# A change to a kernel

A Trainium2 kernel in raw Bass. Each change is traced through the code before it is run; then its result is given, and at the end why.

## The inputs

From the reference program:

~~~python
D_MODEL = 2048
BATCH = 1
SEQ = 256
DEPTH = 2
HEAD_DIM = 128
N_SB_HEADS = D_MODEL // (2 * HEAD_DIM)
N_FOX_HEADS = D_MODEL // (2 * HEAD_DIM)
SB_WIDTH = N_SB_HEADS * HEAD_DIM
FOX_WIDTH = N_FOX_HEADS * HEAD_DIM
IN_WIDTH = 3 * SB_WIDTH + 3 * FOX_WIDTH + N_FOX_HEADS
N_MLA_HEADS = 16
Q_LORA_RANK = 512
KV_LORA_RANK = 512
QK_NOPE_DIM = 128
QK_ROPE_DIM = 64
QK_HEAD_DIM = QK_NOPE_DIM + QK_ROPE_DIM
V_HEAD_DIM = 128
DOWN_WIDTH = Q_LORA_RANK + KV_LORA_RANK + QK_ROPE_DIM
D_FF = 4 * D_MODEL
BLOCK_Q = 128
ROPE_THETA = 10000.0
EPS = 1e-6
FORGET_BIAS_CENTER = 3.0
N_EVEN = (DEPTH + 1) // 2
N_ODD = DEPTH // 2
kernel_name = "hybrid_stickbreak_fox_mla_sqrelu"
_drawn_inputs = setup_inputs
def setup_inputs(seed: int = 0) -> dict:
    key = jax.random.key(seed)
    ks = jax.random.split(key, 24)
    def dense(k, shape, fan_in):
        return jax.random.normal(k, shape, jnp.float32) * (fan_in ** -0.5)
    def gain(k, shape):
        return 1.0 + 0.02 * jax.random.normal(k, shape, jnp.float32)
    x = jax.random.normal(ks[0], (BATCH, SEQ, D_MODEL), jnp.float32)
    offsets = jax.random.randint(ks[1], (BATCH, 1), 0, 2048, dtype=jnp.int32)
    positions = offsets + jnp.arange(SEQ, dtype=jnp.int32)[None, :]
    return {
        "x": x,
        "positions": positions,
        "ln_mix_g": gain(ks[2], (DEPTH, D_MODEL)),
        "ln_mlp_g": gain(ks[3], (DEPTH, D_MODEL)),
        "sf_w_in": dense(ks[4], (N_EVEN, D_MODEL, IN_WIDTH), D_MODEL),
        "sf_b_f": FORGET_BIAS_CENTER + 0.1 * jax.random.normal(ks[5], (N_EVEN, N_FOX_HEADS), jnp.float32),
        "fox_q_g": gain(ks[6], (N_EVEN, HEAD_DIM)),
        "fox_k_g": gain(ks[7], (N_EVEN, HEAD_DIM)),
        "sf_w_o": dense(ks[8], (N_EVEN, SB_WIDTH + FOX_WIDTH, D_MODEL), SB_WIDTH + FOX_WIDTH),
        "mla_w_down": dense(ks[9], (N_ODD, D_MODEL, DOWN_WIDTH), D_MODEL),
        "mla_q_a_g": gain(ks[10], (N_ODD, Q_LORA_RANK)),
        "mla_kv_a_g": gain(ks[11], (N_ODD, KV_LORA_RANK)),
        "mla_w_uq": dense(ks[12], (N_ODD, Q_LORA_RANK, N_MLA_HEADS * QK_HEAD_DIM), Q_LORA_RANK),
        "mla_w_ukv": dense(ks[13], (N_ODD, KV_LORA_RANK, N_MLA_HEADS * (QK_NOPE_DIM + V_HEAD_DIM)), KV_LORA_RANK),
        "mla_q_g": gain(ks[14], (N_ODD, QK_HEAD_DIM)),
        "mla_k_g": gain(ks[15], (N_ODD, QK_HEAD_DIM)),
        "mla_w_o": dense(ks[16], (N_ODD, N_MLA_HEADS * V_HEAD_DIM, D_MODEL), N_MLA_HEADS * V_HEAD_DIM),
        "mlp_w_up": dense(ks[17], (DEPTH, D_MODEL, D_FF), D_MODEL),
        "mlp_w_down": dense(ks[18], (DEPTH, D_FF, D_MODEL), D_FF),
    }
def setup_inputs(seed=0):
    import zlib
    import numpy as np
    out = dict(_drawn_inputs(seed))
    spreads = {}
    factors = {'ln_mix_g': 3.981,
     'sf_b_f': 40.848,
     'fox_q_g': 8.0,
     'fox_k_g': 8.0,
     'mla_q_a_g': 8.0,
     'mla_kv_a_g': 8.0,
     'mla_q_g': 8.0,
     'mla_k_g': 8.0}
    for name, (base, spread) in spreads.items():
        noise = np.random.default_rng([zlib.crc32(name.encode()), seed]).standard_normal(out[name].shape)
        drawn = base * np.exp(spread * noise) if base else spread * noise
        out[name] = __import__('jax').numpy.asarray(drawn.astype(out[name].dtype))
    for name, factor in factors.items():
        out[name] = (out[name] * factor).astype(out[name].dtype)
    return out
~~~

## The kernel

This version passes the check below. Parts that the changes do not touch are left out, as marked.

~~~python
from contextlib import ExitStack
import math
import numpy as np
import concourse.bass as bass
from concourse import mybir
F32 = mybir.dt.float32
F32R = mybir.dt.float32r
I32 = mybir.dt.int32
ALU = mybir.AluOpType
ACT = mybir.ActivationFunctionType
AX_X = mybir.AxisListType.X
P = 128
T = 256
TT = T // P
D = 2048
KT = D // P
HD = 128
# ... lines 18 to 21 left out
NOPE, ROPE = 128, 64
# ... lines 23 to 29 left out
N = 512
AHEAD = 4
# ... lines 32 to 40 left out
        for j, what in enumerate("qkv"):
# ... lines 42 to 54 left out
MLP_PIECES = NB * 64
P_MIX0 = 0
P_MLP0 = 2 * sum(len(c[2]) for c in MIX0)
P_MIX1 = P_MLP0 + MLP_PIECES
P_MLP1 = P_MIX1 + 2 * sum(len(c[2]) for c in MIX1)
# ... lines 60 to 62 left out
    for _, _, loads in chunks:
        for _, kts, _, _, width in loads:
# ... lines 65 to 72 left out
    for name, _, loads in chunks:
# ... lines 74 to 80 left out
def plan_steps():
    plan = {}
# ... lines 83 to 107 left out
    at(AT1["ukv0"] + 1, ("turn_c", 2), ("turn_c", 3))
    for g in range(8):
# ... lines 110 to 112 left out
        if g < 7:
            at(b[1] + 1, ("turn", k))
            at(b[1] + 2, ("turn", q))
            at(b[1] + 3, ("turn", ropes))
        else:
            at(b[1] + 1, ("turn", k), ("turn", q))
            at(b[1] + 2, ("turn", ropes))
        if g < 6:
            at(b[2] + 1, ("scores", h))
            at(b[2] + 2, ("scores", h + 1))
            at(b[2] + 3, ("probs", h))
            at(b[3], ("out", h), ("probs", h + 1))
            at(b[3] + 1, ("out", h + 1))
    o = AT1["o0"]
    at(o, ("scores", 28))
    at(o + 1, ("scores", 29))
    at(o + 2, ("probs", 28))
    at(o + 3, ("out", 28), ("probs", 29), ("scores", 30))
    at(o + 4, ("out", 29), ("probs", 30), ("scores", 31))
    at(o + 5, ("out", 30), ("probs", 31))
    at(o + 6, ("out", 31))
    for at_, chunks in ((AT0, MIX0), (AT1, MIX1)):
        for name, kind, loads in chunks:
            if kind == "rows":
                at(at_[name] + 2 * len(loads) - 1, ("rows", name))
# ... lines 138 to 143 stand in the diff
    return STEPS.get(n, [])
def build(nc, x, positions, ln_mix_g, ln_mlp_g, sf_w_in, sf_b_f, fox_q_g, fox_k_g, sf_w_o,
          mla_w_down, mla_q_a_g, mla_kv_a_g, mla_w_uq, mla_w_ukv, mla_q_g, mla_k_g, mla_w_o,
          mlp_w_up, mlp_w_down, out):
    matrices = {"w_in": sf_w_in[0], "w_o": sf_w_o[0], "w_down": mla_w_down[0], "w_ukv": mla_w_ukv[0],
                "w_uq": mla_w_uq[0], "mla_w_o": mla_w_o[0]}
    with ExitStack() as ctx:
        def sb(name, shape, dt=F32):
            return ctx.enter_context(nc.sbuf_tensor(name, shape, dt))
        def sem(name):
            return ctx.enter_context(nc.semaphore(name))
        xT = sb("xT", [P, KT, T])
        h = sb("h", [P, KT, 2, T], F32R)
        a = sb("a", [P, KT, 2, T], F32R)
        raw = sb("raw", [P, SLOTS, 4 * N])
        halves = sb("halves", [P, SLOTS, 2, 2 * N], F32R)
        nat = sb("nat", [P, 2, TT, N])
# ... lines 161 to 164 left out
        ones = sb("ones", [P, P])
# ... lines 166 to 172 left out
        rope_g = sb("rope_g", [P, 2, ROPE])
# ... lines 174 to 179 left out
        rope_c = sb("rope_c", [P, 2, TT, ROPE])
        rope_s = sb("rope_s", [P, 2, TT, ROPE])
        kpe_ss = sb("kpe_ss", [P, TT])
        st = sb("st", [P, 4, 8])
# ... lines 184 to 194 left out
        rT1 = mix[:, 2048:3072].rearrange("p (b w t) -> p b w t", b=2, w=2)
        kv_tok = mix[:, 3072:6144].rearrange("p (b s h w n) -> p b s h w n", b=3, s=TT, h=2, w=2)
        q_tok = mix[:, 6144:6912].rearrange("p (s h n) -> p s h n", s=TT, h=2)
        k_tok = mix[:, 6912:7424].rearrange("p (s h n) -> p s h n", s=TT, h=2)
        q_rot = mix[:, 7424:7936].rearrange("p (w s h n) -> p w s h n", w=2, s=TT, h=2)
        k_rot = mix[:, 7936:8192].rearrange("p (s h n) -> p s h n", s=TT, h=2)
        narrow_t = nat[:, 0, 0]
        sq_tok = nat[:, 0].rearrange("p s n -> p (s n)")[:, 0:4 * QKD].rearrange("p (m n) -> p m n", m=4)
        vec_rows = nat[0:76, 0, 0, 0:P]
        decay = side[:].rearrange("p (b s) t -> p b s t", b=2)
        kpe = side[:, 0].rearrange("p (s n) -> p s n", s=TT)
        kpe_r = side[:, 1].rearrange("p (s n) -> p s n", s=TT)
        kpe_t = side[:, 2].rearrange("p (s n) -> p s n", s=TT)
        r2 = heads[:, 0, 0:T]
        nacc = heads[:, 1, 0:T]
# ... lines 210 to 214 left out
        s_buf = nat[:, 0].rearrange("p s (k t) -> p (s k) t", t=T)
        y_buf = nat[:, 1].rearrange("p s (k t) -> p (s k) t", t=T)
        zm, e0, sp, w_t = (lambda b: heads[:, b], heads[:, 2], lambda b: heads[:, 3 + b], lambda b: heads[:, 5 + b])
# ... lines 218 to 224 stand in the diff
        hi_done, lo_done = sem("hi_done"), sem("lo_done")
        pieces_used = sem("pieces_used")
        r_ready = sem("r_ready")
        rows_read, cols_read = sem("rows_read"), sem("cols_read")
# ... lines 229 to 244 left out
        normed = sem("normed")
        trig_args, trig_done, rope_ready = sem("trig_args"), sem("trig_done"), sem("rope_ready")
        logf_in, logf_abs, logf_ln, logf_ready = sem("logf_in"), sem("logf_abs"), sem("logf_ln"), sem("logf_ready")
        turned, turn_read = sem("turned"), sem("turn_read")
        c_turned, c_hi, c_ready = sem("c_turned"), sem("c_hi"), sem("c_ready")
        q_scaled, q_roped = sem("q_scaled"), sem("q_roped")
        pool_step = sem("pool_step")
        scores_done, scores_read = sem("scores_done"), sem("scores_read")
        decay_ready = sem("decay_ready")
        max_ready = sem("max_ready")
        exp_done = sem("exp_done")
        probs_ready = sem("probs_ready")
        probs_turned, probs_read, probs_t = sem("probs_turned"), sem("probs_read"), sem("probs_t")
        out_done, out_hi, out_ready = sem("out_done"), sem("out_hi"), sem("out_ready")
        act_step, dve_step = sem("act_step"), sem("dve_step")
        x_final, out_turned, out_stored = sem("x_final"), sem("out_turned"), sem("out_stored")
        out_read, out_read_v = sem("out_read"), sem("out_read_v")
        block = ctx.enter_context(nc.Block())
        def flat(kts, width):
            return kts * width
        def narrow(n):
            return shape_of(n)[1] in (NHG, ROPE)
        def raw_piece(n):
# ... lines 268 to 270 left out
            return piece.rearrange("p (k n) -> p k n", k=kts) if narrow(n) else piece
# ... lines 272 to 275 left out
        def half_piece(n, which):
            kts, width = shape_of(n)
            if narrow(n):
                return narrow_piece(n)[:, :, which]
            return halves[:, n % SLOTS, which, 0:flat(kts, width)]
        gain_rows = [(ln_mix_g.rearrange("l (k p) -> (l k) p", p=P), 0, 32),
# ... lines 282 to 284 left out
                     (fox_q_g, 64, 1), (fox_k_g, 65, 1), (mla_q_g[:, 0:NOPE], 74, 1), (mla_k_g[:, 0:NOPE], 75, 1)]
        @block.sync
        def _(sp_):
# ... lines 288 to 336 left out
        def _(pool):
            made = [0]
            def own(ins):
                made[0] += 1
                ins.then_inc(const_step, 1)
                pool.wait_ge(const_step, made[0])
            own(pool.memset(ident[:], 0.0))
            pool.affine_select(out=ident[:], in_=ident[:], compare_op=ALU.not_equal, fill=1.0, base=0,
                               pattern=[[-1, P]], channel_multiplier=1).then_inc(consts, 1)
            own(pool.memset(ones[:], 1.0))
            pool.memset(ones_gt[:, 0:P], 1.0)
            own(pool.memset(sb_mask[:], 0.0))
            own(pool.memset(sm_mask[:], 0.0))
            pool.affine_select(out=tri_ge[:], in_=ones[:], compare_op=ALU.is_ge, fill=0.0, base=0,
                               pattern=[[-1, P]], channel_multiplier=1)
            pool.affine_select(out=tri_le[:], in_=ones[:], compare_op=ALU.is_ge, fill=0.0, base=0,
                               pattern=[[1, P]], channel_multiplier=-1)
            pool.affine_select(out=ones_gt[:, P:2 * P], in_=ones[:], compare_op=ALU.is_gt, fill=0.0, base=0,
# ... lines 355 to 362 left out
            for n in range(NHG):
                if n >= 2:
                    pool.wait_ge(scores_done, NHG + n - 1)
                for tt in range(TT):
                    ins = pool.tensor_scalar(decay[:, n % 2, tt], tri_le[:], log_f[:, tt, n:n + 1], None, ALU.mult)
                ins.then_inc(decay_ready, 1)
            pool.wait_ge(rope_ready, 1)
            step = [0]
            def mine(ins):
                step[0] += 1
                ins.then_inc(pool_step, 1)
                pool.wait_ge(pool_step, step[0])
            for g in range(8):
                pool.wait_ge(q_scaled, g + 1)
                for tt in range(TT):
                    q = q_tok[:, tt, :, NOPE:QKD]
                    cs = rope_c[:, 0, tt].unsqueeze(1).broadcast_to([P, 2, ROPE])
                    s1 = rope_s[:, 0, tt, 0:HALF].unsqueeze(1).broadcast_to([P, 2, HALF])
                    s2 = rope_s[:, 0, tt, HALF:ROPE].unsqueeze(1).broadcast_to([P, 2, HALF])
                    pool.tensor_tensor(q_rot[:, 0, tt], q, cs, ALU.mult)
                    pool.tensor_tensor(q_rot[:, 1, tt, :, 0:HALF], q[:, :, HALF:ROPE], s1, ALU.mult)
                    ins = pool.tensor_tensor(q_rot[:, 1, tt, :, HALF:ROPE], q[:, :, 0:HALF], s2, ALU.mult)
                mine(ins)
                pool.tensor_tensor(q_rot[:, 0], q_rot[:, 0], q_rot[:, 1], ALU.add).then_inc(q_roped, 1)
                pool.wait_ge(q_roped, g + 1)
        @block.scalar
        def _(act):
            own_steps = [0]
            def own(ins):
                own_steps[0] += 1
                ins.then_inc(act_step, 1)
                act.wait_ge(act_step, own_steps[0])
            def split_hi(n, extra=0):
                if n % 2 == 0:
                    act.wait_ge(raw_loaded[(n // 2) % SLOTS], 16 * (n // 2 // SLOTS + 1) + 16 // (2 * SLOTS) * extra)
                if n >= SLOTS:
                    act.wait_ge(pieces_used, n - SLOTS + 1 + extra)
                nc.scalar.copy(half_piece(n, 0), raw_piece(n)).then_inc(hi_done, 1)
            powers = [0]
            def power(m):
                powers[0] += 1
                act.wait_ge(rows_stat, powers[0])
                own(nc.scalar.activation(st[:, 3, 0:m], st[:, 1, 0:m], ACT.Ln))
                nc.scalar.activation(st[:, 2, 0:m], st[:, 3, 0:m], ACT.Exp, scale=-0.5).then_inc(rows_ln, 1)
            ys = [0]
            def round_y(dst):
                ys[0] += 1
                act.wait_ge(y_done, ys[0])
                nc.scalar.copy(dst, y_buf).then_inc(y_hi, 1)
# ... lines 412 to 416 left out
            for c in range(4):
                act.wait_ge(x_turned, c + 1)
                nc.scalar.copy(xT[:, 4 * c:4 * c + 4, 0:P], psum[:, 2 * c].rearrange("p (k t) -> p k t", k=4))\
# ... lines 420 to 444 left out
            def narrow_copy(name, last_piece, no):
                act.wait_ge(pieces_used, last_piece + 1)
                width = shape_of(last_piece)[1]
                nc.scalar.copy(narrow_t[0:2 * width], psum[0:2 * width, 2 * (no % 2)]).then_inc(narrow_out, 1)
            def rows(name, last_piece, no):
# ... lines 450 to 497 left out
            def turn(t):
                act.wait_ge(turned, t + 1)
                if t < 16:
                    g, what, half = t // 4, (t % 4) // 2, t % 2
# ... lines 502 to 504 left out
                else:
                    g, what = (t - 16) // 3, (t - 16) % 3
                    dst = (kT1, qT1, rT1)[what][:, g % 2]
                    scale = (gains[:, 75:76], q_gain[:, 1:2], None)[what]
                    ins = evict(dst, TURN.rearrange("p (h t) -> p h t", h=2), scale)
                ins.then_inc(turn_read, 1)
            def turn_c(n):
                act.wait_ge(c_turned, n + 1)
                for i in range(2):
                    k = 2 * n + i
                    col = (70 if n < 2 else 66) + k % 4
                    ins = nc.scalar.activation(latent_tile(k)[:, 0], psum[:, 7 - n % 2, i * T:(i + 1) * T], ACT.Copy,
                                               scale=gains[:, col:col + 1])
                ins.then_inc(c_hi, 1)
            def scores(n):
                b = n % 2
                if n < NHG:
                    act.wait_ge(scores_read, n + 1)
                    own(nc.scalar.activation(e0, zm(b), ACT.Abs))
                    own(nc.scalar.activation(w_t(b), e0, ACT.Exp, scale=-1.0))
                    nc.scalar.activation(e0, w_t(b), ACT.Ln, bias=1.0).then_inc(exp_done, 1)
# ... lines 526 to 531 left out
            def probs(n):
                b = n % 2
                if n < NHG:
                    act.wait_ge(probs_read, n + 1)
                    nc.scalar.activation(w_t(b), zm(b), ACT.Exp).then_inc(probs_t, 1)
                else:
                    act.wait_ge(probs_turned, n + 1)
# ... lines 539 to 545 stand in the diff
            def next_norm(c, xs):
                norm = xs // 4
                round_y(h[:, 4 * c:4 * c + 4, 0, :])
                act.wait_ge(x_done, xs + 1)
                if c == 0 and norm:
                    act.wait_ge(acc_ready, norm)
                if c and 3 * norm + c - 1:
                    act.wait_ge(sq_added, 3 * norm + c - 1)
                nc.scalar.activation(sq_new if c else sq_sum, xT[:, 4 * c:4 * c + 4], ACT.Square).then_inc(sq_done, 1)
            def mixer(chunks, start, rows_no, cols0, xs0):
# ... lines 556 to 566 stand in the diff
                            elif what == "first_h":
                                round_y(h[:, 4 * arg:4 * arg + 4, 0, :])
                            elif what == "first_r":
                                power(TT)
                            elif what == "norm_rows":
                                power(TT)
                            else:
                                {"turn": turn, "turn_c": turn_c, "scores": scores, "probs": probs,
                                 "out": head_out}[what](arg)
                        n += 1
                    if kind == "cols":
                        c = int(name[1])
                        right_half(cols0 + c, n)
                        split_hi(n - 1 + AHEAD)
                        next_norm(c, xs0 + c)
            def mlp_block(base, cols0, blk, final, last_layer, y0):
                for c in range(8):
                    for j in range(7):
                        n = base + 8 * c + j + AHEAD
                        if not (last_layer and final and c == 7 and j >= 8 - AHEAD):
                            split_hi(n, 64 * blk)
                    right_half(cols0 + c, base + 8 * c + 8 + 64 * blk)
                    if not (last_layer and final and c == 7):
                        split_hi(base + 8 * c + 7 + AHEAD, 64 * blk)
                    if c < 4:
                        act.wait_ge(y_done, y0 + c + 1 + 4 * blk)
                        nc.scalar.copy(a[:, 4 * c:4 * c + 4, 0, :], y_buf).then_inc(y_hi, 1)
                    elif final and not last_layer:
# ... lines 595 to 605 left out
            for c in range(4):
                act.wait_ge(out_turned, 2 * c + 1)
                nc.scalar.copy(raw[:, c, 0:N], psum[:, 2 * c]).then_inc(out_read, 1)
        @block.vector
        def _(dve):
            own_steps = [0]
            def own(ins):
                own_steps[0] += 1
                ins.then_inc(dve_step, 1)
                dve.wait_ge(dve_step, own_steps[0])
            v = nc.vector
            def split_lo(n, extra=0):
                dve.wait_ge(hi_done, n + 1 + extra)
                v.tensor_tensor(half_piece(n, 1), raw_piece(n), half_piece(n, 0).bitcast(F32), ALU.subtract)\
                 .then_inc(lo_done, 1)
            stats = [0]
            def power(m, inv_count):
                v.tensor_scalar(st[:, 1, 0:m], st[:, 0, 0:m], inv_count, EPS, ALU.mult, ALU.add).then_inc(rows_stat, 1)
# ... lines 624 to 631 left out
            def split_y(dst_lo, dst_hi):
                ys[0] += 1
                dve.wait_ge(y_hi, ys[0])
                v.tensor_tensor(dst_lo, y_buf, dst_hi.bitcast(F32), ALU.subtract).then_inc(split_done, 1)
            def times_gain(c, gain_col):
# ... lines 637 to 639 left out
                v.tensor_tensor(y_buf, xT[:, 4 * c:4 * c + 4], g, ALU.mult).then_inc(y_done, 1)
# ... lines 641 to 670 left out
            v.tensor_scalar(q_gain[:, 1:2], gains[:, 74:75], MLA_SCALE, None, ALU.mult).then_inc(gains_ready, 1)
# ... lines 672 to 687 left out
            def first_r():
                dve.wait_ge(trig_done, 1)
                dve.wait_ge(vecs_loaded, 16 * 3)
                for i, scale in ((0, MLA_SCALE), (1, 1.0)):
                    g1 = rope_g[:, i, 0:HALF].unsqueeze(1).broadcast_to([P, TT, HALF])
                    g2 = rope_g[:, i, HALF:ROPE].unsqueeze(1).broadcast_to([P, TT, HALF])
                    for dst, j, s, g in ((rope_c[:, i, :, 0:HALF], 1, scale, g1), (rope_c[:, i, :, HALF:ROPE], 1, scale, g2),
                                         (rope_s[:, i, :, 0:HALF], 0, -scale, g2), (rope_s[:, i, :, HALF:ROPE], 0, scale, g1)):
                        ins = v.scalar_tensor_tensor(out=dst, in0=trig[:, j], scalar=s, in1=g, op0=ALU.mult, op1=ALU.mult)
# ... lines 697 to 701 left out
                v.tensor_tensor(r_tok[:], st[:, 3, 0:TT], st[:, 2, 0:TT], ALU.mult).then_inc(r_ready, 1)
            normed_no = [0]
            def rows(name, no):
                if name == "f":
# ... lines 706 to 710 left out
                    v.scalar_tensor_tensor(out=log_f[:], in0=fl[:, 1], scalar=0.0, in1=fl[:, 2],
                                           op0=ALU.min, op1=ALU.subtract).then_inc(logf_ready, 1)
                elif name in ("q2", "k2", "q3", "k3"):
# ... lines 714 to 719 left out
                    own(v.tensor_tensor(st[:, 3], st[:, 3], st[:, 2], ALU.mult))
                    v.tensor_tensor(w, w, st[:, 3].unsqueeze(2).broadcast_to([P, 8, HD]), ALU.mult)\
                     .then_inc(normed, 1)
                    normed_no[0] += 1
                    dve.wait_ge(normed, normed_no[0])
                elif name in ("ckv", "cq"):
                    w = nat[:, ("ckv", "cq").index(name)]
                    dve.wait_ge(squared, 1 + (name == "cq"))
                    power(TT, 1.0 / RANK)
                    own(v.tensor_tensor(st[:, 3, 0:TT], st[:, 3, 0:TT], st[:, 2, 0:TT], ALU.mult))
                    dve.wait_ge(rows_read, no + 1)
                    v.tensor_tensor(w, w, st[:, 3, 0:TT].unsqueeze(2).broadcast_to([P, TT, N]), ALU.mult)\
                     .then_inc(normed, 1)
                    normed_no[0] += 1
                    dve.wait_ge(normed, normed_no[0])
                elif name == "kpe":
                    dve.wait_ge(rows_read, no + 1)
                    own(v.tensor_tensor(kpe_t, kpe, kpe, ALU.mult))
                    own(v.tensor_reduce(kpe_ss[:], kpe_t, AX_X, ALU.add))
                    v.tensor_tensor(kpe_r, kpe, rope_c[:, 1], ALU.mult)
                    v.tensor_tensor(kpe_t[:, :, 0:HALF], kpe[:, :, HALF:ROPE], rope_s[:, 1, :, 0:HALF], ALU.mult)
                    own(v.tensor_tensor(kpe_t[:, :, HALF:ROPE], kpe[:, :, 0:HALF], rope_s[:, 1, :, HALF:ROPE], ALU.mult))
                    own(v.tensor_tensor(kpe_r, kpe_r, kpe_t, ALU.add))
                elif name[:2] == "uq":
                    g = int(name[2])
                    q = q_tok.rearrange("p s h n -> p (s h) n")
                    dve.wait_ge(squared, 2 + 2 * g + 2)
                    own(v.tensor_tensor(st[:, 0, 4:8].rearrange("p (s h) -> p s h", s=TT),
                                        st[:, 0, 4:8].rearrange("p (s h) -> p s h", s=TT),
                                        kpe_ss[:].unsqueeze(2).broadcast_to([P, TT, 2]), ALU.add))
                    power(8, 1.0 / QKD)
                    own(v.tensor_tensor(st[:, 3], st[:, 3], st[:, 2], ALU.mult))
                    dve.wait_ge(rows_read, no + 1)
                    v.tensor_tensor(q, q, st[:, 3, 0:4].unsqueeze(2).broadcast_to([P, 4, QKD]), ALU.mult)\
                     .then_inc(q_scaled, 1)
                    rk = st[:, 3, 4:8].rearrange("p (s h) -> p s h", s=TT)
                    v.tensor_tensor(k_rot, kpe_r.unsqueeze(2).broadcast_to([P, TT, 2, ROPE]),
                                    rk.unsqueeze(3).broadcast_to([P, TT, 2, ROPE]), ALU.mult)
                    v.tensor_tensor(k_tok, kv_tok[:, g % 3, :, :, 0], rk.unsqueeze(3).broadcast_to([P, TT, 2, NOPE]),
                                    ALU.mult).then_inc(normed, 1)
                    normed_no[0] += 1
# ... lines 761 to 767 stand in the diff
                dve.wait_ge(c_hi, n + 1)
                for i in range(2):
                    k = 2 * n + i
                    col = (70 if n < 2 else 66) + k % 4
                    tile = latent_tile(k)
                    ins = v.scalar_tensor_tensor(out=tile[:, 1], in0=psum[:, 7 - n % 2, i * T:(i + 1) * T],
                                                 scalar=gains[:, col:col + 1], in1=tile[:, 0].bitcast(F32),
                                                 op0=ALU.mult, op1=ALU.subtract)
                ins.then_inc(c_ready, 1)
            def scores(n):
                b = n % 2
                dve.wait_ge(scores_done, n + 1)
                if n < NHG:
                    v.tensor_tensor(zm(b), SCORES[:, 0:3 * P], sb_mask[:], ALU.add).then_inc(scores_read, 1)
# ... lines 782 to 785 left out
                else:
                    for i, c0, c1 in ((0, 0, P), (1, P, 3 * P)):
                        ins = v.tensor_tensor_reduce(out=zm(b)[:, c0:c1], in0=SCORES[:, c0:c1], in1=sm_mask[:, c0:c1],
# ... lines 789 to 792 left out
                    v.tensor_scalar(nmx[:, b], mx[:, b], -1.0, None, ALU.mult).then_inc(max_ready, 1)
                    dve.wait_ge(exp_done, n + 1)
                    own(v.reciprocal(row_inv[:, b], row_sum[:, b]))
                    v.tensor_scalar(sp(b)[:, 0:P], sp(b)[:, 0:P], row_inv[:, b, 0:1], None, ALU.mult)
                    v.tensor_scalar(sp(b)[:, P:3 * P], sp(b)[:, P:3 * P], row_inv[:, b, 1:2], None, ALU.mult)\
                     .then_inc(probs_ready, 1)
            def probs(n):
                if n < NHG:
                    b = n % 2
                    dve.wait_ge(probs_turned, n + 1)
# ... lines 803 to 809 stand in the diff
                split_lo(piece, extra)
                split_h(c)
                norm = xs // 4
                dve.wait_ge(sq_done, xs + 1)
# ... lines 814 to 816 left out
                if c == 3:
                    own(v.tensor_tensor(sq_sum[:, 0:2], sq_sum[:, 0:2], sq_sum[:, 2:4], ALU.add))
                    v.tensor_tensor(nacc, sq_sum[:, 0], sq_sum[:, 1], ALU.add).then_inc(acc_ready, 1)
            def mixer(chunks, start, rows_no, cols0, xs0, gain_col):
# ... lines 821 to 830 stand in the diff
                                split_h(arg)
                            elif what == "first_r":
                                first_r()
                            elif what == "norm_rows":
                                norm_rows()
                            elif what not in ("turn", "narrow"):
                                {"turn_c": turn_c, "scores": scores, "probs": probs, "out": head_out}[what](arg)
                        n += 1
                    if kind == "cols":
# ... lines 840 to 843 left out
                        v.tensor_tensor(y_buf, psum[:, bank:bank + 4, 0:T], s_buf, ALU.add).then_inc(cols_read, 1)
# ... lines 845 to 847 left out
                        next_norm(c, xs0 + c, gain_col, n - 1 + AHEAD)
            def mlp_block(base, cols0, blk, final, layer, y0):
                last_layer = layer == 1
                for c in range(8):
                    for j in range(7):
                        n = base + 8 * c + j + AHEAD
                        if not (last_layer and final and c == 7 and j >= 8 - AHEAD):
                            split_lo(n, 64 * blk)
                        if c == 4 and j == 5:
                            dve.wait_ge(norm_sum, (NB + 1) * layer + 1 + blk)
                            v.tensor_scalar(r2, psum[:, 4, 0:T], 1.0 / D, EPS, ALU.mult, ALU.add)\
# ... lines 859 to 864 left out
                    v.tensor_tensor(s_buf, psum[:, bank:bank + 4, 0:T], s_buf, ALU.add).then_inc(cols_read, 1)
                    dve.wait_ge(cols_read, cols0 + c + 1 + 8 * blk)
                    if c < 4:
                        v.scalar_tensor_tensor(out=y_buf, in0=s_buf, scalar=0.0, in1=s_buf, op0=ALU.max,
                                               op1=ALU.mult).then_inc(y_done, 1)
                        split_lo(base + 8 * c + 7 + AHEAD, 64 * blk)
                        dve.wait_ge(y_hi, y0 + c + 1 + 4 * blk)
                        v.tensor_tensor(a[:, 4 * c:4 * c + 4, 1, :], y_buf, a[:, 4 * c:4 * c + 4, 0, :].bitcast(F32),
                                        ALU.subtract).then_inc(split_done, 1)
# ... lines 874 to 899 left out
            for c in range(4):
                dve.wait_ge(out_turned, 2 * c + 2)
                v.tensor_copy(raw[:, c, N:2 * N], psum[:, 2 * c + 1]).then_inc(out_read_v, 1)
        @block.tensor
        def _(pe):
            mm = nc.tensor.matmul
# ... lines 906 to 937 left out
            def piece_cols(n, j, set_, src):
                for i in range(2):
                    k = 2 * j + i
                    for m in range(4):
                        bank = psum[:, 4 * set_ + m]
                        cols = slice(i * N + m * P, i * N + (m + 1) * P)
                        for which in ((0, 1) if k == 0 else (1, 0)):
                            if which == 0:
                                last = mm(bank, half_piece(n, 0)[:, cols], src[:, k].rearrange("p s t -> p (s t)"),
                                          start=(k == 0), stop=(k == KT - 1))
                            else:
                                last = mm(bank[:, T:2 * T], half_piece(n, 1)[:, cols], src[:, k, 0],
# ... lines 950 to 952 left out
            for tt in range(TT):
                pe.wait_ge(x_loaded[tt], 16)
                for c in range(4):
                    if (tt, c) == (1, 3):
                        pe.wait_ge(gains_ready, 1)
                    for i in range(4):
                        k = 4 * c + i
                        ins = nc.tensor.transpose(psum[:, 2 * c + tt, i * P:(i + 1) * P],
                                                  raw[:, 2 + tt, k * P:(k + 1) * P], ident[:])
                    ins.then_inc(x_turned, 1)
                if tt == 0:
                    pe.wait_ge(gains_loaded, 16 * len(gain_rows))
                    nc.tensor.transpose(psum[:, 7, 0:76], vec_rows, ident[0:76, 0:76]).then_inc(gains_turned, 1)
            def turn(t):
                if t < 16:
                    g, what, half = t // 4, (t % 4) // 2, t % 2
                    if g < 2:
                        pe.wait_ge(rows_read, 3 * g + what + 1)
                    else:
                        pe.wait_ge(normed, 2 * (g - 2) + what + 1)
                    srcs = [nat[:, what, tt, (2 * half + e) * HD:(2 * half + e + 1) * HD] for e in range(2) for tt in range(TT)]
                else:
                    g, what = (t - 16) // 3, (t - 16) % 3
                    pe.wait_ge(normed, 6 + g + 1)
                    if what == 2:
                        pe.wait_ge(q_roped, g + 1)
                        srcs = [w[:, tt].rearrange("p h n -> p (h n)") for w in (q_rot[:, 0], k_rot) for tt in range(TT)]
                    else:
                        w = (k_tok, q_tok)[what]
                        srcs = [w[:, tt, e, 0:NOPE] for e in range(2) for tt in range(TT)]
                if t:
                    pe.wait_ge(turn_read, t)
                for i, s in enumerate(srcs):
                    ins = nc.tensor.transpose(TURN[:, i * P:(i + 1) * P], s, ident[:])
                ins.then_inc(turned, 1)
            def turn_c(n):
                pe.wait_ge(normed, 5 + n // 2)
                if n >= 2:
                    pe.wait_ge(c_ready, n - 1)
                w = nat[:, n // 2]
                for i in range(2):
                    for tt in range(TT):
                        k = 2 * (n % 2) + i
                        ins = nc.tensor.transpose(psum[:, 7 - n % 2, i * T + tt * P:i * T + (tt + 1) * P],
                                                  w[:, tt, k * P:(k + 1) * P], ident[:])
                ins.then_inc(c_turned, 1)
            def scores(n):
# ... lines 1000 to 1010 left out
                if n < NHG:
                    mm(SCORES[:, 0:2 * P], k[:, 0:P], q, start=True, stop=True)
                    mm(SCORES[:, 2 * P:3 * P], k[:, P:T], q[:, P:T], start=True, stop=True).then_inc(scores_done, 1)
                    return
                first, second = SCORES[:, 0:P], SCORES[:, P:3 * P]
                if n < 16:
# ... lines 1017 to 1019 left out
                    mm(first, q[:, 0:P], k[:, 0:P], start=True, stop=False)
                    mm(first, d[:, 0], gt, start=False, stop=True)
                    mm(second, q[:, P:T], k, start=True, stop=False)
                    mm(second[:, 0:P], log_f[:, 0, n - NHG:n - NHG + 1].broadcast_to([P, P]), gt, start=False, stop=False)
                    mm(second, d[:, 1], ones_gt[:], start=False, stop=True).then_inc(scores_done, 1)
                else:
                    mm(first, q[:, 0:P], k[:, 0:P], start=True, stop=False)
                    mm(first, qr[:, 0:P], kr[:, 0:P], start=False, stop=True)
                    mm(second, q[:, P:T], k, start=True, stop=False)
                    mm(second, qr[:, P:T], kr, start=False, stop=True).then_inc(scores_done, 1)
            def probs(n):
# ... lines 1031 to 1034 left out
                if n < NHG:
                    mm(PROBS[:, 0:3 * P], tri_ge[:], sp(b), start=True, stop=False)
                    mm(PROBS[:, P:2 * P], ones[:], sp(b)[:, 2 * P:3 * P], start=False, stop=True)\
                        .then_inc(probs_turned, 1)
                else:
                    for i in range(3):
                        ins = nc.tensor.transpose(PROBS[:, i * P:(i + 1) * P], sp(b)[:, i * P:(i + 1) * P], ident[:])
                    ins.then_inc(probs_turned, 1)
# ... lines 1043 to 1050 stand in the diff
                    vs = [v_tok[:, g % 2, tt, e * HD:(e + 1) * HD] for tt in range(TT)]
# ... lines 1052 to 1064 stand in the diff
                for name, kind, loads in chunks:
                    count = 2 * len(loads)
                    latent = name[:2] in ("uk", "uq")
                    total = 4 if latent else KT
                    if kind != "cols":
# ... lines 1070 to 1074 left out
                    else:
# ... lines 1076 to 1078 left out
                        elif c >= 2:
                            pe.wait_ge(cols_read, cols0 + c - 1)
                    for j in range(count):
                        kts, _ = shape_of(n)
                        pe.wait_ge(lo_done, n + 1)
                        if kind == "cols":
                            if c == 0:
                                pe.wait_ge(out_ready, heads0 + 2 * j + 2)
                            last = piece_cols(n, j, (cols0 + c) % 2, a)
                        elif latent:
# ... lines 1089 to 1091 left out
                        else:
                            pe.wait_ge(split_done, splits0 + min(4, (kts * (j + 1) + 3) // 4))
                            if kind == "rows":
                                last = piece_rows(n, j * kts, total, no, lambda k, s: h[:, k, s])
                            else:
                                last = piece_narrow(n, j * kts, no)
                        last.then_inc(pieces_used, 1)
                        for what, arg in steps_after(n):
                            if what == "norm_rows":
# ... lines 1101 to 1107 stand in the diff
            def mlp(base, cols0, layer, splits0):
                with pe.Fori(0, NB) as blk:
                    for c in range(8):
                        pe.wait_ge(cols_read, cols0 + c - 1 + 8 * blk)
                        if c == 5:
                            pe.wait_ge(norm_read, NB * layer + 1 + blk)
                        for j in range(8):
# ... lines 1115 to 1122 left out
                            if c == 4 and j == 5:
                                pe.wait_ge(acc_ready, 2 * layer + 1)
                                pe.wait_ge(cols_read, cols0 + c + 8 * blk)
                                mm(psum[:, 4, 0:T], ones[:], nacc, start=True, stop=True).then_inc(norm_sum, 1)
# ... lines 1127 to 1129 left out
            mixer(MIX0, P_MIX0, ROWS0, COLS_WO0, 0, 0)
            mlp(P_MLP0, COLS_MLP0, 0, 4)
            mixer(MIX1, P_MIX1, ROWS1, COLS_WO1, 8 + 4 * NB, 16)
            mlp(P_MLP1, COLS_MLP1, 1, 8 + 4 * NB + 4)
# ... lines 1134 to 1159 left out
~~~

## The check

Each version is built for the chip and then run in the instruction-level simulator with its race detector on. The run must end, and the outputs must be finite and agree with the reference within bounds. A version can fail by a data race, a semaphore race, a deadlock, NaN or inf, wrong values, a read of memory that it has not written, or a refusal by the build. The simulator fills memory that was never written with NaN and refuses most reads of bytes that still belong to an earlier tile.

## Change 1, to the kernel above

~~~diff
--- before.py
+++ after.py
@@ -138,6 +138,9 @@
             elif kind == "narrow":
                 at(at_[name] + 1, ("narrow", name))
                 at(at_[name] + 2, ("rows", name))
+    for n in [*range(P_MIX0, P_MLP0), *range(P_MIX1, P_MLP1)]:
+        if not any(what == "split" for what, _ in plan.get(n, [])):
+            plan.setdefault(n, []).insert(0, ("split", 0))
     return plan
 STEPS = plan_steps()
 def steps_after(n):
@@ -218,7 +221,9 @@
         def latent_tile(k):
             return a[:, 12 + k] if k < 4 else h[:, k]
         psum = ctx.enter_context(nc.psum_tensor("psum", [P, 8, N], F32))
-        SCORES, PROBS, OUT, TURN = psum[:, 4], psum[:, 5], psum[:, 6], psum[:, 7]
+        SCORES, PROBS, TURN = psum[:, 4], psum[:, 5], psum[:, 7]
+        def out_bank(n):
+            return psum[:, 6, n % 2 * T:(n % 2 + 1) * T]
         raw_loaded = [sem(f"raw_loaded{i}") for i in range(SLOTS)]
         x_loaded = [sem(f"x_loaded{i}") for i in range(TT)]
         pos_loaded, gains_loaded, vecs_loaded = sem("pos_loaded"), sem("gains_loaded"), sem("vecs_loaded")
@@ -539,7 +544,7 @@
                     nc.scalar.copy(w_t(b), PROBS[:, 0:3 * P]).then_inc(probs_t, 1)
             def head_out(n):
                 act.wait_ge(out_done, n + 1)
-                nc.scalar.copy(a[:, n % KT, 0], OUT[:, 0:T]).then_inc(out_hi, 1)
+                nc.scalar.copy(a[:, n % KT, 0], out_bank(n)).then_inc(out_hi, 1)
             def right_half(cols, end):
                 act.wait_ge(pieces_used, end)
                 nc.scalar.copy(s_buf, psum[:, 4 * (cols % 2):4 * (cols % 2) + 4, T:2 * T]).then_inc(right_read, 1)
@@ -556,11 +561,11 @@
                 n = start
                 for name, kind, loads in chunks:
                     for j in range(2 * len(loads)):
-                        ends_cols = kind == "cols" and j == 2 * len(loads) - 1
-                        if not ends_cols:
-                            split_hi(n + AHEAD)
                         for what, arg in steps_after(n):
-                            if what == "rows":
+                            if what == "split":
+                                if not (kind == "cols" and j == 2 * len(loads) - 1):
+                                    split_hi(n + AHEAD)
+                            elif what == "rows":
                                 rows(arg, n, rows_no[arg])
                             elif what == "narrow":
                                 narrow_copy(arg, n, rows_no[arg])
@@ -761,7 +766,7 @@
                     dve.wait_ge(normed, normed_no[0])
             def norm_rows():
                 dve.wait_ge(norm_sum, 1 + NB)
-                own(v.tensor_copy(st[:, 0, 0:TT], OUT[:, 0:TT]))
+                own(v.tensor_copy(st[:, 0, 0:TT], psum[:, 6, 0:TT]))
                 power(TT, 1.0 / D)
                 v.tensor_tensor(r_tok[:], st[:, 3, 0:TT], st[:, 2, 0:TT], ALU.mult).then_inc(r_ready, 1)
             def turn_c(n):
@@ -803,7 +808,7 @@
                     v.tensor_tensor(zm(b), zm(b), PROBS[:, 0:3 * P], ALU.subtract).then_inc(probs_read, 1)
             def head_out(n):
                 dve.wait_ge(out_hi, n + 1)
-                v.tensor_tensor(a[:, n % KT, 1], OUT[:, 0:T], a[:, n % KT, 0].bitcast(F32), ALU.subtract)\
+                v.tensor_tensor(a[:, n % KT, 1], out_bank(n), a[:, n % KT, 0].bitcast(F32), ALU.subtract)\
                  .then_inc(out_ready, 1)
             def next_norm(c, xs, gain_col, piece, extra=0):
                 times_gain(c, gain_col)
@@ -821,10 +826,11 @@
                 n = start
                 for name, kind, loads in chunks:
                     for j in range(2 * len(loads)):
-                        if not (kind == "cols" and j == 2 * len(loads) - 1):
-                            split_lo(n + AHEAD)
                         for what, arg in steps_after(n):
-                            if what == "rows":
+                            if what == "split":
+                                if not (kind == "cols" and j == 2 * len(loads) - 1):
+                                    split_lo(n + AHEAD)
+                            elif what == "rows":
                                 rows(arg, rows_no[arg])
                             elif what == "first_h":
                                 times_gain(arg, 0)
@@ -1043,8 +1049,8 @@
             def head_out(n):
                 b = n % 2
                 pe.wait_ge(probs_t, n + 1)
-                if n:
-                    pe.wait_ge(out_ready, n)
+                if n >= 2:
+                    pe.wait_ge(out_ready, n - 1)
                 if n < 16:
                     g, e = n // 4, n % 4
                     pe.wait_ge(rows_read, ROWS0[f"v{g}"] + 1)
@@ -1052,13 +1058,14 @@
                 else:
                     g, e = (n - 16) // 2, n % 2
                     vs = [kv_tok[:, g % 3, tt, e, 1] for tt in range(TT)]
-                mm(OUT[:, 0:T], vs[0], w_t(b)[:, 0:2 * P], start=True, stop=False)
-                mm(OUT[:, P:T], vs[1], w_t(b)[:, 2 * P:3 * P], start=False, stop=True).then_inc(out_done, 1)
+                out = out_bank(n)
+                mm(out, vs[0], w_t(b)[:, 0:2 * P], start=True, stop=False)
+                mm(out[:, P:T], vs[1], w_t(b)[:, 2 * P:3 * P], start=False, stop=True).then_inc(out_done, 1)
             def norm_rows():
                 pe.wait_ge(acc_ready, 2)
                 pe.wait_ge(cols_read, COLS_WO1)
                 for tt in range(TT):
-                    ins = mm(OUT[:, tt:tt + 1], nacc[:, tt * P:(tt + 1) * P], ones[:, 0:1], start=True, stop=True)
+                    ins = mm(psum[:, 6, tt:tt + 1], nacc[:, tt * P:(tt + 1) * P], ones[:, 0:1], start=True, stop=True)
                 ins.then_inc(norm_sum, 1)
             def mixer(chunks, start, rows_no, cols0, splits0, heads0):
                 n = start
@@ -1101,7 +1108,7 @@
                                 norm_rows()
                             elif what == "rows" and arg in ("f", "kpe"):
                                 narrow_back(arg, rows_no[arg])
-                            elif what not in ("rows", "narrow", "first_h", "first_r"):
+                            elif what in ("turn", "turn_c", "scores", "probs", "out"):
                                 {"turn": turn, "turn_c": turn_c, "scores": scores, "probs": probs,
                                  "out": head_out}[what](arg)
                         n += 1
~~~

### Trace

1. The hunks, in order.
- `plan_steps`: every mixer piece without a "split" step gets `("split", 0)` at index 0 of its list.
- `OUT` is replaced by `out_bank(n)`, columns `n % 2 * T` to `(n % 2 + 1) * T` of PSUM bank 6.
- ScalarE `head_out` reads `out_bank(n)`; it waits on `out_done` and increments `out_hi`.
- ScalarE `mixer`: `split_hi(n + AHEAD)` moves under the "split" step (`hi_done`, `pieces_used`, `raw_loaded`).
- VectorE `norm_rows` reads `psum[:, 6, 0:TT]`.
- VectorE `head_out` reads `out_bank(n)`; it waits on `out_hi` and increments `out_ready`.
- VectorE `mixer`: `split_lo(n + AHEAD)` moves under the "split" step (`lo_done`).
- TensorE `head_out`: the wait `out_ready >= n` becomes `out_ready >= n - 1`, for `n >= 2`.
- TensorE `head_out` writes `out_bank(n)`; `norm_rows` writes `psum[:, 6, tt:tt + 1]`.
- TensorE dispatch becomes a list of five names.

2. The split step. Does any split change place or count? The printed plan names no other "split" and the diff adds none, so each piece gets it first in its list, which is where the unconditional call stood. The guard `kind == "cols" and j == 2 * len(loads) - 1` equals the old `ends_cols`. `hi_done` and `lo_done` count as before. On TensorE the test `what in ("turn", "turn_c", "scores", "probs", "out")` passes over "split", so no lookup fails. `STEPS = plan_steps()` is built after the insertion, and all three engines read the same lists.

3. Shapes. A bank holds N = 512 fp32 columns and T = 256. `out_bank(0)` is columns 0 to 255 (bytes 0 to 1023) and `out_bank(1)` is columns 256 to 511 (bytes 1024 to 2047), both in bank 6. `out[:, P:T]` for odd n is columns 384 to 511. The first matmul has moving operand `w_t(b)[:, 0:2 * P]`, 256 columns into 256; the second 128 into 128. The destination `a[:, n % KT, 0]` is [128, 256]. `psum[:, 6, 0:TT]` and `psum[:, 6, tt:tt + 1]` are the same bytes as the old `OUT` slices. All operands fit and are legal: TensorE writes PSUM, ScalarE reads it, VectorE has one PSUM input. Each `out_bank(n)` is fully written by the `start=True` matmul of head n before `out_done` reaches n + 1.

4. Written-bits. Can head n's `start=True` spoil head n - 1's sum? It clears the bits of the whole of bank 6, not the data. Both matmuls of head n - 1 are issued earlier, and the Trainium skill, page "PSUM — Partial Sum Buffer", states that matmuls start and complete in program order. The group of head n - 1 is therefore closed, and head n's second matmul finds the bits its own first matmul set on `out[:, P:T]`. The sums stay right.

5. Same-address reuse. Head n overwrites the half last used by head n - 2. VectorE's `head_out(n - 2)` raises `out_ready` to n - 1, after `dve.wait_ge(out_hi, n - 1)`, which follows ScalarE's copy. For n = 2 the wait is `out_ready >= 1` (head 0 read by both); for n = 17 it is 16 (head 15); for n = 31 it is 30 (head 29). The line `pe.wait_ge(out_ready, n - 1)` closes byte-level reuse.

6. Same-bank overlap. Is TensorE's write of head n ordered after the reads of head n - 1 in the other half of bank 6? The old wait `out_ready >= n` did that; it is gone. The same PSUM page states that two engines on one bank and quadrant collide even at disjoint columns, and that guarding must be by bank, not address. All accesses here cover 128 partitions, so all four quadrants are shared. What remains is any indirect chain.

7. The plan in the second mixer, for g < 6 (h = 16 + 2g by the numbering of `kv_tok`; its definition is left out): the list of piece `b[3]` begins with split, `("out", h)`, `("probs", h + 1)`; that of piece `b[3] + 1` begins with split, `("out", h + 1)`. Take h = 16.
- ScalarE order: `split_hi(b3 + 4)`, `head_out(16)`, `probs(17)`, `split_hi(b3 + 5)`, `head_out(17)`.
- VectorE order: `split_lo(b3 + 4)`, `head_out(16)`, `probs(17)` (empty for n >= NHG in the printed lines), `split_lo(b3 + 5)`, `head_out(17)`.
- TensorE order: piece b3, `head_out(16)`, `probs(17)`, piece b3 + 1, `head_out(17)`.

8. TensorE's waits before `head_out(17)`.
- `pe.wait_ge(probs_t, 18)`: raised by ScalarE's `probs(17)` copy, queued behind its `head_out(16)` copy. This at best covers the ScalarE reader and says nothing of VectorE.
- `pe.wait_ge(lo_done, n + 1)` for piece b3 + 1 needs `lo_done >= b3 + 2`. VectorE runs AHEAD = 4 pieces early, so this value was reached by `split_lo(b3 + 1)`, issued at piece b3 - 3, well before its `head_out(16)`.
- `pe.wait_ge(out_ready, 16)`: met by VectorE's `head_out(15)`.
None of these follows VectorE's `v.tensor_tensor(a[:, 0, 1], out_bank(16), ...)`, which reads columns 0 to 255 of bank 6 while the matmuls of head 17 write columns 256 to 511.

9. Left-out waits. Lines 1031 to 1034 (TensorE `probs`) and 1089 to 1091 (latent pieces) are not printed. The only increment on VectorE's `head_out` is `out_ready`. The next VectorE increment is `lo_done` from `split_lo(b3 + 5)`, value b3 + 6, which TensorE asks for only at piece b3 + 5. A `probs_ready >= 18` wait would be met by VectorE's `scores(17)` at piece `b[2] + 2`, before `head_out(16)`. No VectorE signal exists between `head_out(16)` and TensorE's `head_out(17)` except the one whose wait was loosened.

10. The last trips. At piece o + 5 TensorE runs `head_out(30)`, `probs(31)`; at o + 6 `head_out(31)` waits `probs_t >= 32` and `out_ready >= 30`. VectorE's read of head 30 raises `out_ready` to 31, which the cols wait `heads0 + 2 * j + 2` asks for only at j = 7 (value 32), piece o + 7. The overlap recurs here, fully in printed lines. For heads 28 and 29, `scores(30)` on TensorE sits between, but its waits are left out. The plan of the first mixer is left out too, so an earlier occurrence there is open.

11. Remaining places. Loosening a wait cannot create a cycle, and no increment was added or removed, so there is no deadlock and no count mismatch. Other users of bank 6: `turn_c` for odd n, `piece_cols` set 1 (banks 4 to 7) and `norm_rows`. Head 16 now waits for `out_ready >= 15` instead of 16, but `pe.wait_ge(out_ready, heads0 + 2 * j + 2)` in the first mixer already reached 16 at j = 7. Head 1 has no `out_ready` wait at all, so it too may write bank 6 beside the reads of head 0, unless unprinted plan lines order them.

12. Weighing. The split move is neutral, shapes and sums are right, and address reuse is closed. The one fault is structural: TensorE's write of head n + 1 and VectorE's read of head n share PSUM bank 6 with no ordering semaphore, on each pair (16, 17), (18, 19) and on to (30, 31). The missing order holds on every schedule. The doubt is whether the detector tracks PSUM by bank or only by bytes; by bytes the version would pass. The forecast is a data race in the form of a PSUM bank conflict on bank 6.

Verdict before the run: it fails with a data race (chance of passing: 14 in 100).

### Result

The version failed with a data race.

~~~text
PsumBankConflict: PSUM bank conflict (core 0): PE WRITE(psum) and the earlier DVE READ(psum) both use PSUM bank 6, partitions 0-31, and nothing orders them: the earlier instruction is DVE instruction #304 and engine PE is only synchronized with DVE instructions through #302.
Prior Instruction I-3914 : DVE TensorTensor wait:S[out_hi]>=13 out=[dt.float32r@a_set+6400:[[8192, 128], [1, 256]]] in=[dt.float32@psum_set+3072:[[4096, 128], [1, 256]], dt.float32@a_set+6144:[[8192, 128], [1, 256]]] op=AluOpType.subtract  update:S[out_ready]++1
Current Instruction I-7609 :  PE Matmult wait:S[rows_read]>=13 out=[dt.float32@psum_set+3328:[[4096, 128], [1, 256]]] in=[dt.float32@heads_set+2304:[[2688, 128], [1, 256]], dt.float32@mix_set+5248:[[8192, 128], [1, 128]]] start_tensor_calc=True stop_tensor_calc=False tile_size=(128, 128) tile_position=(0, 0) 
~~~

## Why change 1 failed

Another version passed the same check. Against the failing version (the hunks that bear on the fault; 6 others are left out):

~~~diff
--- before.py
+++ after.py
@@ -221,9 +222,7 @@
         def latent_tile(k):
             return a[:, 12 + k] if k < 4 else h[:, k]
         psum = ctx.enter_context(nc.psum_tensor("psum", [P, 8, N], F32))
-        SCORES, PROBS, TURN = psum[:, 4], psum[:, 5], psum[:, 7]
-        def out_bank(n):
-            return psum[:, 6, n % 2 * T:(n % 2 + 1) * T]
+        SCORES, PROBS, OUT, TURN = psum[:, 4], psum[:, 5], psum[:, 6], psum[:, 7]
         raw_loaded = [sem(f"raw_loaded{i}") for i in range(SLOTS)]
         x_loaded = [sem(f"x_loaded{i}") for i in range(TT)]
         pos_loaded, gains_loaded, vecs_loaded = sem("pos_loaded"), sem("gains_loaded"), sem("vecs_loaded")
@@ -544,7 +563,12 @@
                     nc.scalar.copy(w_t(b), PROBS[:, 0:3 * P]).then_inc(probs_t, 1)
             def head_out(n):
                 act.wait_ge(out_done, n + 1)
-                nc.scalar.copy(a[:, n % KT, 0], out_bank(n)).then_inc(out_hi, 1)
+                if n < 16:
+                    nc.scalar.copy(a[:, n, 0], OUT[:, 0:T]).then_inc(out_hi, 1)
+                else:
+                    if n >= 18:
+                        act.wait_ge(out_ready, n - 1)
+                    nc.scalar.copy(o_buf[:, n % 2], OUT[:, 0:T]).then_inc(out_copied, 1)
             def right_half(cols, end):
                 act.wait_ge(pieces_used, end)
                 nc.scalar.copy(s_buf, psum[:, 4 * (cols % 2):4 * (cols % 2) + 4, T:2 * T]).then_inc(right_read, 1)
@@ -807,9 +825,10 @@
                     dve.wait_ge(probs_turned, n + 1)
                     v.tensor_tensor(zm(b), zm(b), PROBS[:, 0:3 * P], ALU.subtract).then_inc(probs_read, 1)
             def head_out(n):
-                dve.wait_ge(out_hi, n + 1)
-                v.tensor_tensor(a[:, n % KT, 1], out_bank(n), a[:, n % KT, 0].bitcast(F32), ALU.subtract)\
-                 .then_inc(out_ready, 1)
+                if n < 16:
+                    dve.wait_ge(out_hi, n + 1)
+                    v.tensor_tensor(a[:, n, 1], OUT[:, 0:T], a[:, n, 0].bitcast(F32), ALU.subtract)\
+                     .then_inc(out_ready, 1)
             def next_norm(c, xs, gain_col, piece, extra=0):
                 times_gain(c, gain_col)
                 split_lo(piece, extra)
@@ -1049,8 +1067,10 @@
             def head_out(n):
                 b = n % 2
                 pe.wait_ge(probs_t, n + 1)
-                if n >= 2:
-                    pe.wait_ge(out_ready, n - 1)
+                if n >= 17:
+                    pe.wait_ge(out_copied, n - 16)
+                elif n:
+                    pe.wait_ge(out_ready, n)
                 if n < 16:
                     g, e = n // 4, n % 4
                     pe.wait_ge(rows_read, ROWS0[f"v{g}"] + 1)
@@ -1058,14 +1078,13 @@
                 else:
                     g, e = (n - 16) // 2, n % 2
                     vs = [kv_tok[:, g % 3, tt, e, 1] for tt in range(TT)]
-                out = out_bank(n)
-                mm(out, vs[0], w_t(b)[:, 0:2 * P], start=True, stop=False)
-                mm(out[:, P:T], vs[1], w_t(b)[:, 2 * P:3 * P], start=False, stop=True).then_inc(out_done, 1)
+                mm(OUT[:, 0:T], vs[0], w_t(b)[:, 0:2 * P], start=True, stop=False)
+                mm(OUT[:, P:T], vs[1], w_t(b)[:, 2 * P:3 * P], start=False, stop=True).then_inc(out_done, 1)
             def norm_rows():
                 pe.wait_ge(acc_ready, 2)
                 pe.wait_ge(cols_read, COLS_WO1)
                 for tt in range(TT):
-                    ins = mm(psum[:, 6, tt:tt + 1], nacc[:, tt * P:(tt + 1) * P], ones[:, 0:1], start=True, stop=True)
+                    ins = mm(OUT[:, tt:tt + 1], nacc[:, tt * P:(tt + 1) * P], ones[:, 0:1], start=True, stop=True)
                 ins.then_inc(norm_sum, 1)
             def mixer(chunks, start, rows_no, cols0, splits0, heads0):
                 n = start
~~~

The message names heads 12 and 13 of the first mixer. The VectorE read waits `out_hi>=13`, so n = 12: it writes `a_set+6400` (12 × 512 + 256) and reads `psum_set+3072` (6 × 512), columns 0 to 255 of bank 6. The matmul writes `psum_set+3328`, columns 256 to 511, which is `out_bank(13)`.

TensorE now waits `pe.wait_ge(out_ready, n - 1)`, value 12, met by the read of head 11. The read of head 12 raises `out_ready` to 13, which nothing awaits before that matmul. The passing kernel had the same read, protected by `pe.wait_ge(out_ready, n)`.

The rule comes from the Trainium skill, page "PSUM — Partial Sum Buffer": two engines must not use one bank and quadrant at once, even at disjoint columns. The message agrees. By that page an overlap on a chip raises `PSUM_COLLISION` and the reader mostly gets wrong data (not run).

The repair cures the fault. It returns to `OUT[:, 0:T]` and restores `pe.wait_ge(out_ready, n)` for heads 1 to 16. For heads 16 and up, VectorE no longer reads PSUM in `head_out`; ScalarE alone copies out and raises `out_copied`, and head n ≥ 17 waits `out_copied >= n - 16`, the count after the copy of head n − 1.

The trace in hindsight. Step 6 decided it: the dropped wait `out_ready >= n`, with both halves in bank 6. The result settles step 12's doubt: between two engines the detector tracks PSUM by bank, not only by bytes. It also settles step 10's open point: the conflict comes first in the first mixer, at heads 12 and 13, earlier than the pairs step 12 lists; those were not reached. Step 11's suspicion about head 1 was not what the message reported. Step 11's list of other users of bank 6 is incomplete: the opening transposes into `psum[:, 2 * c + tt, i * P:(i + 1) * P]` (c = 3, tt = 0) and the closing ScalarE copy from `psum[:, 2 * c]` (c = 3) use it too; the message concerns neither.

Step 10's "fully in printed lines" is false: TensorE's `probs(31)` runs between `head_out(30)` and `head_out(31)`, and its waits are left out. Steps 2, 7 and 9 also rested on left-out lines: the rest of the plan, the definition of `h`, and TensorE's waits.

To carry over. When a PSUM output is double-buffered and the producer's wait is loosened by one trip, compute the bank of each buffer. Two column halves of one bank on the same partitions still need the matmul ordered after every other engine's read of the previous trip.
